# A change to a kernel

A Trainium2 kernel in raw Bass. Each change is traced through the code before it is run; then its result is given, and at the end why.

## The inputs

From the reference program:

~~~python
D_MODEL = 1024
BATCH = 1
SEQ = 256
DEPTH = 1
N_MIXERS = 2
D_RNN = 1280
LRU_BLOCKS = 16
LRU_BLOCK_W = D_RNN // LRU_BLOCKS
CONV_W = 4
LRU_C = 8.0
N_HEADS = 16
N_KV_HEADS = 4
HEAD_DIM = 64
GROUP = N_HEADS // N_KV_HEADS
WINDOW = 128
ATT_BLOCK = WINDOW
Q_DIM = N_HEADS * HEAD_DIM
KV_DIM = N_KV_HEADS * HEAD_DIM
QKV_DIM = Q_DIM + 2 * KV_DIM
N_GROUPS = 4
EXPERTS_PER_GROUP = 8
N_EXPERTS = N_GROUPS * EXPERTS_PER_GROUP
TOP_K = 2
D_EXPERT = 512
MOE_BLOCK = 128
ALPHA = (2 * DEPTH) ** 0.25
BETA = (8 * DEPTH) ** -0.25
LN_EPS = 1e-5
N_REC_LAYERS = (DEPTH + N_MIXERS - 1) // N_MIXERS
N_ATT_LAYERS = DEPTH // N_MIXERS
DEPTH_2 = 2
ALPHA_2 = (2 * DEPTH_2) ** 0.25
BETA_2 = (8 * DEPTH_2) ** -0.25
N_A = (DEPTH_2 + 1) // 2
N_B = DEPTH_2 // 2
D_FF = 2816
ML_HEADS = 4
ML_DQK = D_MODEL // (2 * ML_HEADS)
ML_DV = D_MODEL // ML_HEADS
ML_QK = ML_HEADS * ML_DQK
ML_PROJ = 2 * ML_QK + 2 * D_MODEL + 4 * ML_HEADS
CHUNK = 64
N_Q_HEADS = D_MODEL // HEAD_DIM
BLOCK = 128
def setup_inputs(seed=0):
    out = dict(first_inputs(seed))
    for name, value in second_inputs(seed + 1).items():
        if name != "x":
            out[name + "_2"] = value
    return out
def setup_inputs(seed=0):
    import zlib
    import numpy as np
    out = dict(_drawn_inputs(seed))
    spreads = {}
    factors = {'rec_conv_b': 2.821,
     'rec_b_r': 34.006,
     'rec_b_i': 26.102,
     'moe_b_group': 4.853,
     'moe_b_expert': 4.93,
     'ml_norm_g_2': 26.488,
     'at_sink_2': 31.648}
    for name, (base, spread) in spreads.items():
        noise = np.random.default_rng([zlib.crc32(name.encode()), seed]).standard_normal(out[name].shape)
        drawn = base * np.exp(spread * noise) if base else spread * noise
        out[name] = __import__('jax').numpy.asarray(drawn.astype(out[name].dtype))
    for name, factor in factors.items():
        out[name] = (out[name] * factor).astype(out[name].dtype)
    return out
~~~

## The kernel

This version passes the check below. Parts that the changes do not touch are left out, as marked.

~~~python
from contextlib import ExitStack
import numpy as np
import concourse.bass as bass
from concourse import mybir
F32 = mybir.dt.float32
F32R = mybir.dt.float32r
I32 = mybir.dt.int32
ALU = mybir.AluOpType
ACT = mybir.ActivationFunctionType
AX_X = mybir.AxisListType.X
P = 128
T = 256
TT = T // P
D = 1024
KT = D // P
HALF = 512
D_RNN, BW, CONV = 1280, 80, 4
CH = D_RNN // P
GROUPS = CH // 2
PERIOD = int(np.lcm(BW, P)) // P
def gate_tiles():
    tiles, col = [], 0
    for c in range(PERIOD):
        lo, hi, row = c * P, c * P + P, [(c, 0, P)]
        if lo % BW:
            row.append((c - 1, 0, -(-(BW - lo % BW) // 32) * 32))
        if hi % BW:
            first = (P - hi % BW) // 32 * 32
            row.append((c + 1, first, P - first))
        tiles.append([])
        for a, first, rows in row:
            tiles[c].append((a, first, rows, col))
            col += rows
    return tiles, col
GATE_TILES, GATE_COLS = gate_tiles()
ALPHA = 2.0 ** 0.25
EPS = 1e-5
NG, EPG, NE = 4, 8, 32
C = 64
SLOTS = 2 * T
BLOCKS = T // C
ALPHA_2 = 4.0 ** 0.25
FF, FSTEP = 2816, 256
NSTEP = FF // FSTEP
MLH, DQK, DV = 4, 128, 256
NH, HD, NKV = 16, 64, 4
WINDOW = 128
NEG = -1e30
UNIT = 2048
RING = 12
N_LN = 8
WARM = (0, 8)
SPLIT_NORMS = (1, 3, 4, 6)
NORM_AFTER = (2, 4, 5, 7)
class Own:
    def __init__(self, eng, sem):
        self.eng, self.sem, self.n = eng, sem, 0
    def did(self, ins):
        ins.then_inc(self.sem, 1)
        self.n += 1
        return self.n
    def then(self, ins):
        self.eng.wait_ge(self.sem, self.did(ins))
def build(nc, A, out):
    ctx = ExitStack()
    with ctx:
        def sb(name, shape, dt=F32):
            return ctx.enter_context(nc.sbuf_tensor(name, shape, dt))
        def sem(name):
            return ctx.enter_context(nc.semaphore(name))
        ring = sb("ring", [P, RING, UNIT])
        arena_at = nc.sbuf_base
        arena = sb("arena", [P, 6 * UNIT])
        split = [[nc.alloc_sbuf_tensor_at(f"split_{kind}_{part}", [P, UNIT], F32R,
                                          offset=arena_at + (2 * j + i) * UNIT * 4)
                  for i, part in enumerate(("hi", "lo"))] for j, kind in enumerate("gud")]
        x_tok = sb("x_tok", [P, TT, D])
        xT = sb("xT", [P, KT, T])
        parts_at = nc.sbuf_base
        x_parts = sb("x_parts", [P, 2 * KT * T])
        x_hi, x_lo = [nc.alloc_sbuf_tensor_at(f"x_{part}", [P, KT, T], F32R, offset=parts_at + i * KT * T * 4)
                      for i, part in enumerate(("hi", "lo"))]
        h_hi = sb("h_hi", [P, 2, 2, T], F32R)
        h_lo = sb("h_lo", [P, 2, 2, T], F32R)
        work = sb("work", [P, 4 * T])
        silu = work[:, 0:2 * T].rearrange("p (a t) -> p a t", a=2)
        h_raw = work[:, 2 * T:].rearrange("p (a t) -> p a t", a=2)
        gb_row = sb("gb_row", [P, 2, D])
        ident = sb("ident", [P, P])
        upper = sb("upper", [P, P])
        lower = sb("lower", [P, P])
        strict = sb("strict", [P, P])
        ones = sb("ones", [P, P])
        misc_raw = sb("misc_raw", [8 * CH, P])
        misc = sb("misc", [P, 8 * CH])
        ng_raw = sb("ng_raw", [KT, P])
        ngT = sb("ngT", [P, KT])
        stats = sb("stats", [P, 2, 2, 6])
        mean_var = sb("mean_var", [P, 2, 2])
        rstd = sb("rstd", [P, 2])
        var_eps = sb("var_eps", [P, 2])
        neg_half = sb("neg_half", [P, 8])
        bank = [ctx.enter_context(nc.psum_tensor(f"bank{i}", [P, HALF], F32)) for i in range(8)]
        landed = [sem(f"landed{i}") for i in range(RING)]
        s_x, s_misc, s_gbrow, s_out = sem("s_x"), sem("s_misc"), sem("s_gbrow"), sem("s_out")
        consts, own_dve, own_pool = sem("consts"), sem("own_dve"), sem("own_pool")
        unit = lambda n: ring[:, n % RING, :]
        rec_w_in = A["rec_w_in"][0].rearrange("(k p) n -> p k n", p=P)
# ... lines 109 to 112 left out
        UR = 3 * GROUPS
        UA = 2 * RING
        UM = 6 * NE
        def unit_view(n, k):
            return unit(n).rearrange("p (k n) -> p k n", k=k)
        recA_used = sem("recA_used")
        block = ctx.enter_context(nc.Block())
        G = {}
        for name in ("ln_in", "ln_var", "ln_rstd", "ln_half", "ln_tr", "ln_evac", "ln_lo"):
            G[name] = sem(name)
        r = {n: sem("rec_" + n) for n in ("gelu", "x_sb", "conv", "ri_mm", "tanh", "sqrt",
                                          "t", "y", "const", "q")}
        buf = lambda a: [arena[:, a + g * 512:a + g * 512 + 512].rearrange("p (b t) -> p b t", b=2)
# ... lines 126 to 130 left out
        lam_q = sb("lam_q", [P, 12, CH])
        mo = {n: sem("moe_" + n) for n in (
            "logit", "e1", "e2", "exp1", "exp2", "assign", "rank", "pos", "gath", "gath_ev", "start", "xe",
            "ha", "hb", "silu", "h", "tr", "hT", "y", "ysb", "h0", "diag", "rows", "rows_sb", "sel", "comb")}
        xs = arena[:, 0:KT * 768].rearrange("p (k s) -> p k s", k=KT)
        onehot = arena[:, 6144:7168].rearrange("p (t s) -> p t s", t=TT)
# ... lines 137 to 145 left out
        RT = work
# ... lines 147 to 150 left out
        def rt(a, *shape):
            n = int(np.prod(shape))
            v = RT[:, a:a + n]
            if len(shape) == 2:
                return v.rearrange("p (a b) -> p a b", b=shape[1])
            if len(shape) == 3:
                return v.rearrange("p (a b c) -> p a b c", b=shape[1], c=shape[2])
            return v
# ... lines 159 to 180 left out
        def sync_program(sp):
# ... lines 182 to 213 left out
            def first_free(slot):
                if slot >= UR - RING:
                    sp.wait_ge(recA_used, slot + 1)
                    sp.sem_inc(landed[slot], 16)
                elif slot < UR - RING - 1:
                    sp.wait_ge(recA_used, RING + slot + 1)
                else:
                    sp.wait_ge(G["ln_in"], 2 * TT)
# ... lines 222 to 225 left out
                    def free(j, p=p):
                        if j < 4:
                            sp.wait_ge(mo["ha"] if j < 2 else mo["hb"], 2 * it + p - 1)
                        else:
                            sp.wait_ge(mo["y"], 2 * it + p - 1)
                    expert_loads(2 * it + p, p, free)
            sp.wait_ge(mo["start"], 1)
            over = sp.value_load(start_i[0:1, NE:NE + 1])
            with sp.If(over > C):
                overflow_loads(sp)
            later_loads(sp)
            rows = out[0].rearrange("(t p) d -> t p d", p=P)
            for t in range(TT):
                for hf in range(2):
                    h = slice(hf * HALF, (hf + 1) * HALF)
                    sp.wait_ge(G["ln_half"], 4 * (N_LN - 1) + 2 * t + hf + 1)
                    sp.dma_start(rows[t][:, h], x_tok[:, t, h]).then_inc(s_out, 16)
            sp.wait_ge(s_out, 64)
        in2 = [A["ffn_w_in_2"][l, i].rearrange("(k p) n -> p k n", p=P) for l in range(2) for i in range(2)]
        out2 = [A["ffn_w_out_2"][l, i].rearrange("(k p) d -> p k d", p=P) for l in range(2) for i in range(2)]
        ml_in = A["ml_w_in_2"][0].rearrange("(k p) n -> p k n", p=P)
        ml_out = A["ml_w_out_2"][0].rearrange("(k p) d -> p k d", p=P)
        at_in = A["at_w_in_2"][0].rearrange("(k p) n -> p k n", p=P)
        at_out = A["at_w_out_2"][0].rearrange("(k p) d -> p k d", p=P)
        f_lo = [sem(f"ffn_lo_{k}") for k in "gud"]
        f_hi = [sem(f"ffn_hi_{k}") for k in "gud"]
        f_mm = [sem(f"ffn_mm_{k}") for k in "gud"]
        f_silu, f_h, f_hhi, f_hlo = sem("ffn_silu"), sem("ffn_h"), sem("ffn_hhi"), sem("ffn_hlo")
        mx_tr, mx_act, mx_dve = sem("mix_turned"), sem("mix_act"), sem("mix_dve")
        ml = {n: sem("ml_" + n) for n in ("gp", "af", "l", "logf", "cum", "diag", "q", "k", "v", "o", "qs", "ks", "vs",
                                          "os", "b", "mask", "s", "nm", "exp", "p", "tr", "pt", "h", "h3", "ve", "rs",
                                          "y", "param", "exp0")}
        at = {n: sem("at_" + n) for n in ("k", "v", "q", "ka", "kd", "vd", "qa", "qd", "s", "nm", "p", "tr", "pt", "o",
                                          "ds", "sum", "oe", "iota")}
        FIRST = UA + UM
        units = []
        at_unit = {}
        def add_ffn(f):
            at_unit["f", f] = FIRST + len(units)
            order = [(0, 0), (1, 0)]
            for s_ in range(NSTEP - 1):
                order += [(0, s_ + 1), (1, s_ + 1), (2, s_)]
            order += [(2, NSTEP - 1)]
            for kind, s_ in order:
                at_unit["f", f, kind, s_] = FIRST + len(units)
                if kind < 2:
                    src, k = in2[f][:, :, kind * FF + s_ * FSTEP:kind * FF + (s_ + 1) * FSTEP], KT
                else:
                    src, k = out2[f][:, 2 * s_:2 * s_ + 2, :], 2
                units.append((k, src, (f_lo[kind], NSTEP * f + s_ + 1)))
        def add_columns(name, w, c, used, n):
            for j in range(2):
                at_unit[name, n + j] = FIRST + len(units)
                units.append((4, w[:, 4 * j:4 * j + 4, c * 512:(c + 1) * 512], used))
            return n + 2
        def add_rows(name, w, n, L):
            for j in range(4):
                at_unit[name, n + j] = FIRST + len(units)
                units.append((2, w[:, 2 * j:2 * j + 2, :], (G["ln_in"], 4 * L + 4)))
        add_ffn(0)
        n_ = 0
        for c_, used_ in enumerate(((ml["q"], 2), (ml["k"], 2), (ml["v"], 2), (ml["v"], 4), (ml["o"], 2), (ml["o"], 4))):
            n_ = add_columns("ml", ml_in, c_, used_, n_)
        add_rows("ml", ml_out, n_, 3)
# ... lines 290 to 296 left out
        def unit_used(n):
            if n < FIRST:
                e, j = (n - UA) // 6, (n - UA) % 6
                return (mo["ha"] if j < 2 else mo["hb"] if j < 4 else mo["y"]), e + 1
            return units[n - FIRST][2]
        def later_loads(sp):
            for n in range(FIRST, FIRST + len(units)):
                k, src, _ = units[n - FIRST]
                sp.wait_ge(*unit_used(n - RING))
                sp.dma_start(unit_view(n, k), src).then_inc(landed[n % RING], 16)
        def here(eng, n):
            eng.wait_ge(landed[n % RING], 16 * (n // RING + 1))
        ov = {n: sem("ov_" + n) for n in ("load", "xe", "h", "silu", "hm", "tr", "hT", "y", "ysb", "sel", "comb")}
        def each_overflow(eng):
            with eng.Fori(1, BLOCKS) as b:
                with eng.Fori(0, NE) as e:
                    yield (b - 1) * NE + e, b, e
        def overflow_loads(sp):
            sp.wait_ge(mo["y"], NE)
            for n, b, e in each_overflow(sp):
                sp.wait_ge(ov["y"], n + 1)
                for j in range(6):
                    w = (w1, w3)[j % 2] if j < 4 else w2
                    k0, kn = (4 * (j // 2), 4) if j < 4 else (2 * (j - 4), 2)
                    src = w[bass.ds(e, 1), :, k0:k0 + kn, :].rearrange("e p k f -> (e p) k f")
                    sp.dma_start(unit_view(j, kn), src).then_inc(ov["load"], 16)
        def pool_program(pool):
# ... lines 324 to 336 left out
            nc.gpsimd.iota(iota_s[:], pattern=[[1, SLOTS]], base=0, channel_multiplier=0,
                           allow_small_or_imprecise_dtypes=True).then_inc(consts, 1)
            for j in range(2):
                pool.wait_ge(consts, 6 + j)
                nc.gpsimd.iota(slot_p[64 * j:64 * j + 64, :], pattern=[[0, 1]], base=0, channel_multiplier=1,
                               allow_small_or_imprecise_dtypes=True).then_inc(consts, 1)
            pool.wait_ge(consts, 8)
            nc.gpsimd.iota(i_8m, pattern=[[1, EPG]], base=-64, channel_multiplier=0,
                           allow_small_or_imprecise_dtypes=True).then_inc(consts, 1)
            pool.dma_start(misc_raw[0:CONV * CH, :], A["rec_conv_w"][0].rearrange("k (n p) -> (k n) p", p=P)).then_inc(s_misc, 16)
            for j, name in enumerate(("rec_conv_b", "rec_b_r", "rec_b_i", "rec_lambda")):
# ... lines 348 to 366 left out
        def norm_pool(pool, L):
            g_src, b_src, s = (A["ln_g"], A["ln_b"], L) if L < 2 else (A["ln_g_2"], A["ln_b_2"], L - 2)
            gs = g_src.rearrange("l s d -> (l s) d")[s:s + 1, :]
            bs = b_src.rearrange("l s d -> (l s) d")[s:s + 1, :]
            if L > 0:
                pool.wait_ge(G["ln_half"], 4 * L)
            pool.dma_start(gb_row[:, 0, :], gs.broadcast_to((P, D))).then_inc(s_gbrow, 16)
            pool.dma_start(gb_row[:, 1, :], bs.broadcast_to((P, D))).then_inc(s_gbrow, 16)
            for t in range(TT):
                pool.wait_ge(G["ln_var"], 2 * L + t + 1)
                nc.gpsimd.tensor_tensor(rstd[:, t:t + 1], var_eps[:, t:t + 1], neg_half[:, 0:1], ALU.pow) \
                    .then_inc(G["ln_rstd"], 1)
        def norm_dve(dve, own, L, alpha):
            def residual(t, hf):
                dve.wait_ge(G["ln_in"], 4 * L + 2 * t + hf + 1)
                v = x_tok[:, t, hf * HALF:(hf + 1) * HALF]
                own.then(nc.vector.scalar_tensor_tensor(out=v, in0=v, scalar=alpha, in1=bank[2 * t + hf][:],
                                                        op0=ALU.mult, op1=ALU.add))
                own.did(nc.vector.bn_stats(stats[:, t, hf, :], v))
            def moments(t):
                dve.wait_ge(own_dve, own.n)
                own.then(nc.vector.bn_aggr(mean_var[:, t, :], stats[:, t, :, :].rearrange("p a b -> p (a b)")))
                nc.vector.tensor_scalar(var_eps[:, t:t + 1], mean_var[:, t, 1:2], EPS, None, ALU.add).then_inc(G["ln_var"], 1)
            def centred(t, hf):
                h = slice(hf * HALF, (hf + 1) * HALF)
                own.did(nc.vector.scalar_tensor_tensor(out=x_tok[:, t, h], in0=x_tok[:, t, h], scalar=mean_var[:, t, 0:1],
                                                       in1=gb_row[:, 0, h], op0=ALU.subtract, op1=ALU.mult))
            def scaled(t, hf):
                h = slice(hf * HALF, (hf + 1) * HALF)
                dve.wait_ge(own_dve, own.n)
                dve.wait_ge(G["ln_rstd"], 2 * L + t + 1)
                nc.vector.scalar_tensor_tensor(out=x_tok[:, t, h], in0=x_tok[:, t, h], scalar=rstd[:, t:t + 1],
                                               in1=gb_row[:, 1, h], op0=ALU.mult, op1=ALU.add).then_inc(G["ln_half"], 1)
# ... lines 400 to 422 left out
        def turned(t, b):
            return bank[4 + 2 * t + b][:].rearrange("p (k j) -> p k j", k=4)
        def norm_evac_act(act, L):
            to = x_hi if L in SPLIT_NORMS else xT
            for t in range(TT):
                for b in range(2):
                    act.wait_ge(G["ln_tr"], 4 * L + 2 * t + b + 1)
                    nc.scalar.activation(to[:, 4 * b:4 * b + 4, t * P:(t + 1) * P], turned(t, b), ACT.Copy).then_inc(G["ln_evac"], 1)
        def keep_warm(pe, n):
            for i in range(n):
                nc.tensor.matmul(bank[7][:, 0:P], ident[:], ident[:], start=True, stop=True)
        def norm_pe(pe, L):
            for t in range(TT):
                keep_warm(pe, WARM[t])
                for k in range(KT):
                    if k % 4 == 0:
                        pe.wait_ge(G["ln_half"], 4 * L + 2 * t + k // 4 + 1)
                    i = nc.tensor.transpose(bank[4 + 2 * t + k // 4][:, (k % 4) * P:(k % 4 + 1) * P],
                                            x_tok[:, t, k * P:(k + 1) * P], ident[:])
                    if k % 4 == 3:
                        i.then_inc(G["ln_tr"], 1)
        def xT_ready(pe, L):
            pe.wait_ge(G["ln_evac"], 4 * (L + 1))
# ... lines 446 to 457 left out
        GATE_PIECES = 2 * len(pieces)
        def columns(n, o):
            for b in range(2):
                for k in range(KT):
                    i = nc.tensor.matmul(o[:, b * T:(b + 1) * T], unit_view(n, KT)[:, k, b * P:(b + 1) * P],
                                         xT[:, k, :], start=(k == 0), stop=(k == KT - 1))
            i.then_inc(recA_used, 1)
# ... lines 465 to 530 left out
        def rec_act(act):
            for b in (0, 2):
                act.wait_ge(s_xT0, b + 1)
                nc.scalar.activation(xT[:, 2 * b:2 * b + 2, :], bank[b][:].rearrange("p (a t) -> p a t", a=2), ACT.Copy).then_inc(s_xT0b, 1)
            for g in range(GROUPS):
                act.wait_ge(recA_used, g + 1)
# ... lines 537 to 540 left out
            for g in range(GROUPS + 2):
                if g < GROUPS:
# ... lines 543 to 547 left out
                    nc.scalar.activation(xp[g % 2][:, :, CONV - 1:], bank[(GROUPS + g) % 2][:].rearrange("p (b t) -> p b t", b=2),
                                         ACT.Copy).then_inc(r["x_sb"], 1)
                if g >= 2:
                    q = g - 2
# ... lines 552 to 636 left out
        def moe_pe(pe):
# ... lines 638 to 650 left out
            nc.tensor.matmul(bank[2][:, 0:NE], ones[:], A12[:, 0, :], start=True, stop=False)
            nc.tensor.matmul(bank[2][:, 0:NE], ones[:], A12[:, 1, :], start=False, stop=True).then_inc(mo["rank"], 1)
            pe.wait_ge(mo["pos"], 1)
            for k in range(KT):
# ... lines 655 to 666 left out
            def hidden(e, p, count):
                pe.wait_ge(mo["xe"], e + 1)
                for k in range(KT):
                    for j in range(2):
                        n = 6 * p + 2 * (k // 4) + j
                        if k % 4 == 0:
                            pe.wait_ge(landed[n], count)
                        i = nc.tensor.matmul(bank[4 + p][64 * j:64 * j + 64, :], xe[p][:, k, :], unit_view(n, 4)[:, k % 4, :],
                                             start=(k == 0), stop=(k == KT - 1))
                    if k % 4 == 3:
                        i.then_inc(mo["ha"] if k < 4 else mo["hb"], 1)
            def down(e, p, count):
                pe.wait_ge(mo["hT"], e + 1)
                for k in range(4):
                    n = 6 * p + 4 + k // 2
                    if k % 2 == 0:
                        pe.wait_ge(landed[n], count)
                    for j in range(2):
                        i = nc.tensor.matmul(bank[6][64 * j:64 * j + 64, :], hT_e[p][:, k, :],
                                             unit_view(n, 2)[:, k % 2, j * HALF:(j + 1) * HALF], start=(k == 0), stop=(k == 3))
                i.then_inc(mo["y"], 1)
            def turn(e, p):
                pe.wait_ge(mo["h"], e + 1)
                for k in range(4):
                    i = nc.tensor.transpose(bank[7][:, k * P:(k + 1) * P], h_e[:, k * P:(k + 1) * P], ident[:])
                i.then_inc(mo["tr"], 1)
            def combine(e, p, first=False, last=False):
                pe.wait_ge(mo["ysb"], e + 1)
                pe.wait_ge(mo["sel"], e + 1)
                for t in range(TT):
                    for j in range(2):
                        i = nc.tensor.matmul(bank[2 * t + j][:], pick_e[p][64 * j:64 * j + 64, t * P:(t + 1) * P],
                                             y_e[p][64 * j:64 * j + 64, :], start=first, stop=last, skip_group_check=True)
                        if last:
                            i.then_inc(G["ln_in"], 1)
                if not last:
                    i.then_inc(mo["comb"], 1)
# ... lines 704 to 751 left out
        def moe_dve(dve, own):
# ... lines 753 to 764 left out
            def first_max(dst, values, vmax, n):
                for t in range(TT):
                    own.did(nc.vector.scalar_tensor_tensor(out=dst[:, t, :], in0=values[:, t, :], scalar=vmax[:, t:t + 1],
                                                           in1=i_8m[:, 0:n], op0=ALU.is_ge, op1=ALU.mult))
                dve.wait_ge(own_dve, own.n)
                th(nc.vector.tensor_reduce(v_m, dst, AX_X, ALU.min))
                for t in range(TT):
                    own.did(nc.vector.tensor_scalar(dst[:, t, :], dst[:, t, :], v_m[:, t:t + 1], None, ALU.is_equal))
                dve.wait_ge(own_dve, own.n)
# ... lines 774 to 843 left out
            def select(e, p):
                at_e = place[:, 0, e:e + 1] if isinstance(e, int) else place[:, 0, bass.ds(e, 1)]
                nc.vector.scalar_tensor_tensor(out=pick_e[p], in0=rows_b[:, 0, :], scalar=at_e, in1=rows_b[:, 2, :],
                                               op0=ALU.is_equal, op1=ALU.mult).then_inc(own_sel, 1)
                nc.vector.scalar_tensor_tensor(out=sel_tmp, in0=rows_b[:, 1, :], scalar=at_e, in1=rows_b[:, 3, :],
                                               op0=ALU.is_equal, op1=ALU.mult).then_inc(own_sel, 1)
            def select_sum(p, s):
                nc.vector.tensor_tensor(pick_e[p], pick_e[p], sel_tmp, ALU.add).then_inc(s, 1)
            def expert(e, p, first=False):
                if not first:
                    dve.wait_ge(mo["comb"], e - 1)
                select(e, p)
                dve.wait_ge(own_sel, 2 * e + 2)
                select_sum(p, mo["sel"])
                dve.wait_ge(mo["silu"], e + 1)
                nc.vector.tensor_tensor(h_e[64:128, :], sil_e[64:128, :], bank[4 + p][64:128, :], ALU.mult).then_inc(mo["h"], 1)
                dve.wait_ge(mo["tr"], e + 1)
                nc.vector.tensor_copy(hT_e[p], bank[7][:].rearrange("p (k c) -> p k c", k=4)[:, :, C:]).then_inc(mo["hT"], 1)
# ... lines 862 to 867 left out
            with dve.If(over > C):
                dve.wait_ge(mo["comb"], NE - 1)
                for n, b, e in each_overflow(dve):
# ... lines 871 to 877 left out
                    select_sum(0, ov["sel"])
                    dve.wait_ge(ov["silu"], n + 1)
                    nc.vector.tensor_tensor(h_e[64:128, :], sil_e[64:128, :], bank[4][64:128, :], ALU.mult).then_inc(ov["hm"], 1)
                    dve.wait_ge(ov["tr"], n + 1)
                    nc.vector.tensor_copy(hT_e[0], bank[7][:].rearrange("p (k c) -> p k c", k=4)[:, :, C:]).then_inc(ov["hT"], 1)
            ffn_first_dve(dve, 0)
        def moe_act(act):
# ... lines 885 to 888 left out
            for k in range(0, KT, 2):
                act.wait_ge(mo["gath"], k + 1)
                nc.scalar.activation(xs[:, k, 0:SLOTS], bank[k][:], ACT.Copy).then_inc(mo["gath_ev"], 1)
            def gate(e, p):
                act.wait_ge(mo["hb"], e + 1)
                nc.scalar.activation(sil_e[64:128, :], bank[4 + p][0:64, :], ACT.Silu).then_inc(mo["silu"], 1)
            def keep(e, p, first=False):
                act.wait_ge(mo["y"], e + 1)
                if not first:
                    act.wait_ge(mo["comb"], e - 1)
                nc.scalar.activation(y_e[p], bank[6][:], ACT.Copy).then_inc(mo["ysb"], 1)
            gate(0, 0)
            gate(1, 1)
            keep(0, 0, True)
            gate(2, 0)
            keep(1, 1, True)
            gate(3, 1)
            keep(2, 0)
# ... lines 907 to 912 left out
            with act.If(over > C):
                act.wait_ge(mo["comb"], NE - 1)
                for n, b, e in each_overflow(act):
                    act.wait_ge(ov["h"], n + 2)
                    nc.scalar.activation(sil_e[64:128, :], bank[4][0:64, :], ACT.Silu).then_inc(ov["silu"], 1)
                    act.wait_ge(ov["y"], n + 2)
                    act.wait_ge(ov["comb"], n + 1)
                    nc.scalar.activation(y_e[0], bank[6][:], ACT.Copy).then_inc(ov["ysb"], 1)
        def moe_pool(pool, own):
            pool.wait_ge(mo["start"], 1)
            pool.wait_ge(mo["gath_ev"], KT)
            def pick(e, p):
                at = pool.value_load(start_i[0:1, bass.ds(e, 1)] if not isinstance(e, int) else start_i[0:1, e:e + 1],
                                     min_val=0, max_val=SLOTS)
                nc.gpsimd.tensor_copy(xe[p], xs[:, :, bass.ds(at, C)]).then_inc(mo["xe"], 1)
            pick(0, 0)
            pick(1, 1)
            with pool.Fori(1, NE // 2) as it:
                for p in range(2):
                    pool.wait_ge(mo["hb"], 2 * it + p - 1)
                    pick(2 * it + p, p)
            over = pool.value_load(start_i[0:1, NE:NE + 1])
            with pool.If(over > C):
                pool.wait_ge(mo["hb"], NE)
                for n, b, e in each_overflow(pool):
                    pool.wait_ge(ov["h"], n + 1)
                    at = pool.value_load(start_i[0:1, bass.ds(e, 1)], min_val=0, max_val=SLOTS)
                    nc.gpsimd.tensor_copy(xe[0], xs[:, :, bass.ds(at + C * b, C)]).then_inc(ov["xe"], 1)
        pairs = ((0, 0), (0, 1), (1, 0))
        xp_ = (x_hi, x_lo)
        hp_ = (h_hi, h_lo)
        def slots(f):
            return (split[1], split[0], split[2]) if f == 2 else (split[0], split[1], split[2])
        def place_of(f, kind, s_):
            return slots(f)[0 if kind == 2 and s_ == NSTEP - 1 else kind]
        def up_bank(kind, s_):
            return bank[kind if s_ == 0 else 4 + 2 * (s_ % 2) + kind]
        def slot_free(act, f, kind, s_):
            if kind == 2 and s_ == NSTEP - 1:
                act.wait_ge(f_mm[0], NSTEP * (f + 1))
            elif kind == 2 and s_ > 0:
                act.wait_ge(f_mm[2], (NSTEP - 2) * f + s_)
            elif s_ > 0:
                act.wait_ge(f_mm[kind], NSTEP * f + s_)
            elif f > 0 and kind > 0:
                act.wait_ge(G["ln_in"], 4 * (NORM_AFTER[f - 1] + 1))
            elif f > 0:
                act.wait_ge(f_mm[1], NSTEP * f)
        def split_act(act, f, kind, s_):
            n = at_unit["f", f, kind, s_]
            here(act, n)
            slot_free(act, f, kind, s_)
            nc.scalar.activation(place_of(f, kind, s_)[0][:], unit(n), ACT.Copy).then_inc(f_hi[kind], 1)
        def split_dve(dve, f, kind, s_):
            n = at_unit["f", f, kind, s_]
            dve.wait_ge(f_hi[kind], NSTEP * f + s_ + 1)
            hi, lo = place_of(f, kind, s_)
            nc.vector.tensor_tensor(lo[:], unit(n), hi[:].bitcast(F32), ALU.subtract) \
                .then_inc(f_lo[kind], 1)
        def ffn_first_act(act, f):
            split_act(act, f, 0, 0)
        def ffn_first_dve(dve, f):
            split_dve(dve, f, 0, 0)
        def ffn_act(act, f):
            split_act(act, f, 1, 0)
            for s_ in range(NSTEP):
                c = NSTEP * f + s_
                act.wait_ge(f_mm[0], c + 1)
                if c:
                    act.wait_ge(f_h, c)
                nc.scalar.activation(silu, up_bank(0, s_)[:].rearrange("p (a t) -> p a t", a=2),
                                     ACT.Silu).then_inc(f_silu, 1)
                split_act(act, f, *((0, s_ + 1) if s_ < NSTEP - 1 else (2, s_)))
                act.wait_ge(f_h, c + 1)
                nc.scalar.activation(h_hi[:, s_ % 2], h_raw, ACT.Copy).then_inc(f_hhi, 1)
                if s_ < NSTEP - 1:
                    split_act(act, f, 1, s_ + 1)
                    split_act(act, f, 2, s_)
        def ffn_dve(dve, f):
            split_dve(dve, f, 1, 0)
            for s_ in range(NSTEP):
                c = NSTEP * f + s_
                split_dve(dve, f, *((0, s_ + 1) if s_ < NSTEP - 1 else (2, s_)))
                dve.wait_ge(f_silu, c + 1)
                dve.wait_ge(f_mm[1], c + 1)
                if c:
                    dve.wait_ge(f_hhi, c)
                    dve.wait_ge(f_hlo, c)
                nc.vector.scalar_tensor_tensor(out=h_raw, in0=silu, scalar=0.5,
                                               in1=up_bank(1, s_)[:].rearrange("p (a t) -> p a t", a=2),
                                               op0=ALU.mult, op1=ALU.mult).then_inc(f_h, 1)
                dve.wait_ge(f_hhi, c + 1)
                nc.vector.tensor_tensor(h_lo[:, s_ % 2], h_raw, h_hi[:, s_ % 2].bitcast(F32), ALU.subtract).then_inc(f_hlo, 1)
                if s_ < NSTEP - 1:
                    split_dve(dve, f, 1, s_ + 1)
                    split_dve(dve, f, 2, s_)
        def ffn_pe(pe, f, L):
            n_split = SPLIT_NORMS.index(L)
            def up_first():
                pe.wait_ge(f_lo[0], NSTEP * f + 1)
                w_hi, w_lo = place_of(f, 0, 0)
                for low in range(2):
                    for m in range(2):
                        for k in range(KT):
                            if m == 0 and k % 4 == 0:
                                if low:
                                    pe.wait_ge(G["ln_lo"], 4 * n_split + 2 * (k // 4) + 2)
                                else:
                                    pe.wait_ge(G["ln_evac"], 4 * L + 3 + k // 4)
                            at = slice(k * FSTEP + m * P, k * FSTEP + (m + 1) * P)
                            for w, x in ((w_hi, x_lo),) if low else ((w_hi, x_hi), (w_lo, x_hi)):
                                i = nc.tensor.matmul(up_bank(0, 0)[:, m * T:(m + 1) * T], w[:, at], x[:, k, :],
                                                     start=(not low and m == 0 and k == 0 and w is w_hi),
                                                     stop=(low == 1 and k == KT - 1), skip_group_check=True)
                i.then_inc(f_mm[0], 1)
            def up(kind, s_, c):
                pe.wait_ge(f_lo[kind], c + 1)
                for m in range(2):
                    for k in range(KT):
                        for j, (a, b) in enumerate(pairs):
                            w = place_of(f, kind, s_)[a][:, k * FSTEP + m * P:k * FSTEP + (m + 1) * P]
                            i = nc.tensor.matmul(up_bank(kind, s_)[:, m * T:(m + 1) * T], w, xp_[b][:, k, :],
                                                 start=(k == 0 and j == 0), stop=(k == KT - 1 and j == 2))
                i.then_inc(f_mm[kind], 1)
            def down(s_, c, first=False):
                weights = place_of(f, 2, s_)
                pe.wait_ge(f_hlo, c + 1)
                pe.wait_ge(f_lo[2], c + 1)
                for t in range(TT):
                    for k in range(2):
                        for j, (a, b) in enumerate(pairs):
                            for hf in range(2):
                                w = weights[b][:, k * D + hf * HALF:k * D + (hf + 1) * HALF]
                                i = nc.tensor.matmul(bank[2 * t + hf][:], hp_[a][:, s_ % 2, k, t * P:(t + 1) * P], w,
                                                     start=(first and k == 0 and j == 0), stop=False)
                i.then_inc(f_mm[2], 1)
            def down_last():
                for t in range(TT):
                    for hf in range(2):
                        for s_ in (NSTEP - 2, NSTEP - 1):
                            weights = place_of(f, 2, s_)
                            if t == 0 and hf == 0:
                                pe.wait_ge(f_hlo, NSTEP * f + s_ + 1)
                                pe.wait_ge(f_lo[2], NSTEP * f + s_ + 1)
                            for k in range(2):
                                for j, (a, b) in enumerate(pairs):
                                    w = weights[b][:, k * D + hf * HALF:k * D + (hf + 1) * HALF]
                                    i = nc.tensor.matmul(bank[2 * t + hf][:], hp_[a][:, s_ % 2, k, t * P:(t + 1) * P], w,
                                                         start=False, stop=(s_ == NSTEP - 1 and k == 1 and j == 2))
                        i.then_inc(G["ln_in"], 1)
            base = NSTEP * f
# ... lines 1064 to 1084 left out
        MS = sb("ml_small", [P, 192])
# ... lines 1086 to 1097 left out
        def ms(a, *shape):
            n = int(np.prod(shape))
            v = MS[:, a:a + n]
            return v.rearrange("p (a b) -> p a b", b=shape[1]) if len(shape) == 2 else \
                v.rearrange("p (a b c) -> p a b c", b=shape[1], c=shape[2]) if len(shape) == 3 else v
        gp = MS[:, 0:32].rearrange("p (t d w h) -> p t d w h", t=TT, d=2, w=2)
# ... lines 1104 to 1113 left out
        AS = sb("at_small", [P, 192])
# ... lines 1115 to 1120 left out
        ML_U = lambda n: at_unit["ml", n]
# ... lines 1122 to 1129 left out
            def heads(u0, banks, s):
                for j in range(2):
                    here(pe, ML_U(u0 + j))
                for h in range(MLH):
                    for k in range(KT):
                        w = unit_view(ML_U(u0 + k // 4), 4)[:, k % 4, h * P:(h + 1) * P]
                        i = nc.tensor.matmul(bank[banks[h // 2]][:, (h % 2) * T:(h % 2) * T + T], w, xT[:, k, :],
                                             start=(k == 0), stop=(k == KT - 1))
                    if h % 2:
                        i.then_inc(s, 1)
            def rows(u0, banks, s, free):
                for hf in range(2):
                    for j in range(2):
                        here(pe, ML_U(u0 + 2 * hf + j))
                    for t in range(TT):
                        if free and free[2 * hf + t]:
                            pe.wait_ge(*free[2 * hf + t])
                        for k in range(KT):
                            w = unit_view(ML_U(u0 + 2 * hf + k // 4), 4)[:, k % 4, :]
                            i = nc.tensor.matmul(bank[banks[2 * hf + t]][:], xT[:, k, t * P:(t + 1) * P], w,
                                                 start=(k == 0), stop=(k == KT - 1))
                        i.then_inc(s, 1)
# ... lines 1152 to 1174 left out
            def scores(h):
                for t in range(TT):
                    i = nc.tensor.matmul(bank[2 + h % 2][:, t * T:(t + 1) * T], q_T[:, h, t * P:(t + 1) * P], k_T[:, h, :],
                                         start=True, stop=True)
                i.then_inc(ml["s"], 1)
# ... lines 1180 to 1219 left out
        def ml_act(act):
# ... lines 1221 to 1224 left out
            for j in range(2):
                act.wait_ge(ml["q"], j + 1)
                nc.scalar.activation(q_T[:, 2 * j:2 * j + 2, :], bank[1 + j][:].rearrange("p (a t) -> p a t", a=2),
                                     ACT.Copy).then_inc(ml["qs"], 1)
            for j in range(4):
                hf, t = j // 2, j % 2
                act.wait_ge(ml["o"], j + 1)
                nc.scalar.activation(o_t[:, t, hf * HALF:(hf + 1) * HALF], bank[2 + j][:], ACT.Tanh, scale=0.5).then_inc(ml["os"], 1)
            def exps(h):
                act.wait_ge(ml["nm"], h + 1)
                for t in range(TT):
                    for d in range(2):
                        nc.scalar.activation(Wb[h % 2][:, t, d, :], Wb[h % 2][:, t, d, :], ACT.Exp,
                                             bias=n_m[h % 2][:, t, d:d + 1])
                nc.scalar.activation(floor[h % 2], floor[h % 2], ACT.Exp).then_inc(ml["exp"], 1)
            exps(0)
            exps(1)
            for h in range(MLH):
                act.wait_ge(ml["tr"], h + 1)
                nc.scalar.activation(p_T[h % 2], bank[4][:].rearrange("p (s j) -> p s j", s=TT), ACT.Copy).then_inc(ml["pt"], 1)
                if h + 2 < MLH:
                    exps(h + 2)
# ... lines 1247 to 1357 left out
        def ml_pool(pool, own):
            own.did(nc.gpsimd.memset(mask, 0.0))
            pool.wait_ge(own_pool, own.n)
            nc.gpsimd.affine_select(out=mask[:, 0, :], in_=mask[:, 0, :], compare_op=ALU.is_ge, fill=NEG, base=P,
                                    pattern=[[-1, 3 * P]], channel_multiplier=1).then_inc(ml["mask"], 1)
            nc.gpsimd.affine_select(out=mask[:, 1, :], in_=mask[:, 1, :], compare_op=ALU.is_ge, fill=NEG, base=-P,
                                    pattern=[[1, 3 * P]], channel_multiplier=-1).then_inc(ml["mask"], 1)
            for h in range(MLH):
                pool.wait_ge(ml["ve"], h + 1)
                nc.gpsimd.tensor_tensor(rs4, ve4, neg_half[:, 0:TT], ALU.pow).then_inc(ml["rs"], 1)
# ... lines 1368 to 1370 left out
        NSB = 3
# ... lines 1372 to 1377 left out
        AT_U = lambda n: at_unit["at", n]
# ... lines 1379 to 1405 left out
            def scores(h):
                if h == 0:
                    pe.wait_ge(at["ka"], 1)
                    pe.wait_ge(at["kd"], 1)
                c, r0, g = h // 2, (h % 2) * HD, h // 4
                pe.wait_ge(at["qa"] if c // 2 % 2 == 0 else at["qd"], c // 4 + 1)
                for t in range(TT):
                    i = nc.tensor.matmul(bank[h % 2][:, t * T:(t + 1) * T], qa_T[r0:r0 + HD, c, t * P:(t + 1) * P],
                                         ka_T[r0:r0 + HD, g, :], start=True, stop=True)
                i.then_inc(at["s"], 1)
# ... lines 1416 to 1428 left out
            def mix(h):
                g = h // 4
                pe.wait_ge(at["pt"], h + 1)
                if h % 4 == 0 and g >= 2:
                    pe.wait_ge(at["oe"], g - 1)
                ob = bank[4 + g % 2][:].rearrange("p (t h d) -> p t h d", t=TT, h=4)
                for t in range(TT):
                    for s_ in range(TT):
                        i = nc.tensor.matmul(ob[:, t, h % 4, :], pa_T[h % 2][:, s_, t * P:(t + 1) * P],
                                             va_t[:, s_, g * HD:(g + 1) * HD], start=(s_ == 0), stop=(s_ == 1))
                i.then_inc(at["o"], 1)
# ... lines 1440 to 1449 left out
        def at_act(act):
            act.wait_ge(at["k"], 1)
            nc.scalar.activation(ka_T[:, 0:2, :], bank[0][:].rearrange("p (a t) -> p a t", a=2), ACT.Copy).then_inc(at["ka"], 1)
            for j in (0, 2):
                act.wait_ge(at["q"], j + 1)
                nc.scalar.activation(qa_T[:, 2 * j:2 * j + 2, :], bank[3 + j][:].rearrange("p (a t) -> p a t", a=2), ACT.Copy) \
                    .then_inc(at["qa"], 1)
            def evac(h):
                act.wait_ge(at["tr"], h + 1)
                if h >= 2:
                    act.wait_ge(at["o"], h - 1)
                nc.scalar.activation(pa_T[h % 2], bank[2 + h % 2][:].rearrange("p (s j) -> p s j", s=TT), ACT.Copy).then_inc(at["pt"], 1)
            for h in range(NH):
                act.wait_ge(at["nm"], h + 1)
# ... lines 1464 to 1493 left out
            def finish(g):
                dve.wait_ge(at["sum"], g + 1)
                h4 = slice(4 * g, 4 * g + 4)
                th(nc.vector.tensor_tensor(a_rec[:, :, h4], a_sum[:, :, h4], a_ds[:, :, h4], ALU.add))
                th(nc.vector.reciprocal(a_rec[:, :, h4], a_rec[:, :, h4]))
                dve.wait_ge(at["o"], 4 * g + 4)
                for t in range(TT):
                    i = nc.vector.tensor_tensor(o_tok[:, t, g * 256:(g + 1) * 256].rearrange("p (h d) -> p h d", h=4),
                                                bank[4 + g % 2][:, t * T:(t + 1) * T].rearrange("p (h d) -> p h d", h=4),
                                                a_rec[:, t, h4].unsqueeze(2).broadcast_to((P, 4, HD)), ALU.mult)
                i.then_inc(at["oe"], 1)
# ... lines 1505 to 1530 left out
        def at_pool(pool, own):
            nc.gpsimd.iota(dist, pattern=[[-1, 3 * P]], base=P, channel_multiplier=1,
                           allow_small_or_imprecise_dtypes=True).then_inc(at["iota"], 1)
        @block.tensor
        def _(pe):
# ... lines 1536 to 1594 left out
        def _(sp):
            sync_program(sp)
        @block.gpsimd
        def _(pool):
            pool_program(pool)
_INS = ['x', 'rec_w_in', 'rec_conv_w', 'rec_conv_b', 'rec_w_r', 'rec_b_r', 'rec_w_i', 'rec_b_i', 'rec_lambda',
# ... lines 1601 to 1603 left out
def kernel(**inputs):
# ... lines 1605 to 1610 left out
    for name in _INS:
        a = _np.ascontiguousarray(inputs[name])
        arrays[f"in_{name}_dram"] = a
        args[name] = nc.dram_tensor(f"in_{name}_dram", a.shape, _mybir.dt.from_np(a.dtype), kind="ExternalInput").ap()
    out = nc.dram_tensor("out_0_dram", (1, T, D), F32, kind="ExternalOutput").ap()
# ... lines 1616 to 1619 left out
~~~

## The check

Each version is built for the chip and then run in the instruction-level simulator with its race detector on. The run must end, and the outputs must be finite and agree with the reference within bounds. A version can fail by a data race, a semaphore race, a deadlock, NaN or inf, wrong values, a read of memory that it has not written, or a refusal by the build. The simulator fills memory that was never written with NaN and refuses most reads of bytes that still belong to an earlier tile.

## Change 1, to the kernel above

~~~diff
--- before.py
+++ after.py
@@ -78,8 +78,8 @@
         xT = sb("xT", [P, KT, T])
         parts_at = nc.sbuf_base
         x_parts = sb("x_parts", [P, 2 * KT * T])
-        x_hi, x_lo = [nc.alloc_sbuf_tensor_at(f"x_{part}", [P, KT, T], F32R, offset=parts_at + i * KT * T * 4)
-                      for i, part in enumerate(("hi", "lo"))]
+        x_both = nc.alloc_sbuf_tensor_at("x_both", [P, KT, 2, T], F32R, offset=parts_at)
+        x_hi, x_lo = x_both[:, :, 0, :], x_both[:, :, 1, :]
         h_hi = sb("h_hi", [P, 2, 2, T], F32R)
         h_lo = sb("h_lo", [P, 2, 2, T], F32R)
         work = sb("work", [P, 4 * T])
@@ -250,6 +250,7 @@
         f_lo = [sem(f"ffn_lo_{k}") for k in "gud"]
         f_hi = [sem(f"ffn_hi_{k}") for k in "gud"]
         f_mm = [sem(f"ffn_mm_{k}") for k in "gud"]
+        f_gpart, f_gsum, f_upart, f_usum = sem("ffn_gpart"), sem("ffn_gsum"), sem("ffn_upart"), sem("ffn_usum")
         f_silu, f_h, f_hhi, f_hlo = sem("ffn_silu"), sem("ffn_h"), sem("ffn_hhi"), sem("ffn_hlo")
         mx_tr, mx_act, mx_dve = sem("mix_turned"), sem("mix_act"), sem("mix_dve")
         ml = {n: sem("ml_" + n) for n in ("gp", "af", "l", "logf", "cum", "diag", "q", "k", "v", "o", "qs", "ks", "vs",
@@ -939,14 +940,13 @@
                     at = pool.value_load(start_i[0:1, bass.ds(e, 1)], min_val=0, max_val=SLOTS)
                     nc.gpsimd.tensor_copy(xe[0], xs[:, :, bass.ds(at + C * b, C)]).then_inc(ov["xe"], 1)
         pairs = ((0, 0), (0, 1), (1, 0))
-        xp_ = (x_hi, x_lo)
         hp_ = (h_hi, h_lo)
         def slots(f):
             return (split[1], split[0], split[2]) if f == 2 else (split[0], split[1], split[2])
         def place_of(f, kind, s_):
             return slots(f)[0 if kind == 2 and s_ == NSTEP - 1 else kind]
-        def up_bank(kind, s_):
-            return bank[kind if s_ == 0 else 4 + 2 * (s_ % 2) + kind]
+        def up_bank(kind, m):
+            return bank[4 + 2 * kind + m]
         def slot_free(act, f, kind, s_):
             if kind == 2 and s_ == NSTEP - 1:
                 act.wait_ge(f_mm[0], NSTEP * (f + 1))
@@ -974,37 +974,58 @@
         def ffn_first_dve(dve, f):
             split_dve(dve, f, 0, 0)
         def ffn_act(act, f):
+            def second_part(kind, to, s):
+                for m in range(2):
+                    i = nc.scalar.activation(to[:, m, :], up_bank(kind, m)[:, T:2 * T], ACT.Copy)
+                i.then_inc(s, 1)
             split_act(act, f, 1, 0)
             for s_ in range(NSTEP):
                 c = NSTEP * f + s_
                 act.wait_ge(f_mm[0], c + 1)
                 if c:
                     act.wait_ge(f_h, c)
-                nc.scalar.activation(silu, up_bank(0, s_)[:].rearrange("p (a t) -> p a t", a=2),
-                                     ACT.Silu).then_inc(f_silu, 1)
+                if s_ > 0:
+                    second_part(0, silu, f_gpart)
+                else:
+                    nc.scalar.activation(silu, bank[0][:].rearrange("p (a t) -> p a t", a=2), ACT.Silu).then_inc(f_silu, 1)
                 split_act(act, f, *((0, s_ + 1) if s_ < NSTEP - 1 else (2, s_)))
+                if s_ > 0:
+                    act.wait_ge(f_gsum, c - f)
+                    nc.scalar.activation(silu, silu, ACT.Silu).then_inc(f_silu, 1)
+                act.wait_ge(f_mm[1], c + 1)
+                if c:
+                    act.wait_ge(f_hhi, c)
+                    act.wait_ge(f_hlo, c)
+                second_part(1, h_raw, f_upart)
+                if s_ < NSTEP - 1:
+                    split_act(act, f, 1, s_ + 1)
                 act.wait_ge(f_h, c + 1)
                 nc.scalar.activation(h_hi[:, s_ % 2], h_raw, ACT.Copy).then_inc(f_hhi, 1)
                 if s_ < NSTEP - 1:
-                    split_act(act, f, 1, s_ + 1)
                     split_act(act, f, 2, s_)
         def ffn_dve(dve, f):
+            def add_first_part(kind, to, s):
+                for m in range(2):
+                    i = nc.vector.tensor_tensor(to[:, m, :], up_bank(kind, m)[:, 0:T], to[:, m, :], ALU.add)
+                i.then_inc(s, 1)
             split_dve(dve, f, 1, 0)
             for s_ in range(NSTEP):
                 c = NSTEP * f + s_
+                if s_ > 0:
+                    dve.wait_ge(f_gpart, c - f)
+                    add_first_part(0, silu, f_gsum)
                 split_dve(dve, f, *((0, s_ + 1) if s_ < NSTEP - 1 else (2, s_)))
+                dve.wait_ge(f_upart, c + 1)
+                add_first_part(1, h_raw, f_usum)
                 dve.wait_ge(f_silu, c + 1)
-                dve.wait_ge(f_mm[1], c + 1)
-                if c:
-                    dve.wait_ge(f_hhi, c)
-                    dve.wait_ge(f_hlo, c)
-                nc.vector.scalar_tensor_tensor(out=h_raw, in0=silu, scalar=0.5,
-                                               in1=up_bank(1, s_)[:].rearrange("p (a t) -> p a t", a=2),
+                dve.wait_ge(f_usum, c + 1)
+                nc.vector.scalar_tensor_tensor(out=h_raw, in0=silu, scalar=0.5, in1=h_raw,
                                                op0=ALU.mult, op1=ALU.mult).then_inc(f_h, 1)
+                if s_ < NSTEP - 1:
+                    split_dve(dve, f, 1, s_ + 1)
                 dve.wait_ge(f_hhi, c + 1)
                 nc.vector.tensor_tensor(h_lo[:, s_ % 2], h_raw, h_hi[:, s_ % 2].bitcast(F32), ALU.subtract).then_inc(f_hlo, 1)
                 if s_ < NSTEP - 1:
-                    split_dve(dve, f, 1, s_ + 1)
                     split_dve(dve, f, 2, s_)
         def ffn_pe(pe, f, L):
             n_split = SPLIT_NORMS.index(L)
@@ -1021,18 +1042,25 @@
                                     pe.wait_ge(G["ln_evac"], 4 * L + 3 + k // 4)
                             at = slice(k * FSTEP + m * P, k * FSTEP + (m + 1) * P)
                             for w, x in ((w_hi, x_lo),) if low else ((w_hi, x_hi), (w_lo, x_hi)):
-                                i = nc.tensor.matmul(up_bank(0, 0)[:, m * T:(m + 1) * T], w[:, at], x[:, k, :],
+                                i = nc.tensor.matmul(bank[0][:, m * T:(m + 1) * T], w[:, at], x[:, k, :],
                                                      start=(not low and m == 0 and k == 0 and w is w_hi),
                                                      stop=(low == 1 and k == KT - 1), skip_group_check=True)
                 i.then_inc(f_mm[0], 1)
             def up(kind, s_, c):
                 pe.wait_ge(f_lo[kind], c + 1)
+                if kind == 0 and s_ > 1:
+                    pe.wait_ge(f_gsum, c - f - 1)
+                if kind == 1 and s_ > 0:
+                    pe.wait_ge(f_usum, c)
+                w_hi, w_lo = place_of(f, kind, s_)
                 for m in range(2):
+                    o = up_bank(kind, m)
                     for k in range(KT):
-                        for j, (a, b) in enumerate(pairs):
-                            w = place_of(f, kind, s_)[a][:, k * FSTEP + m * P:k * FSTEP + (m + 1) * P]
-                            i = nc.tensor.matmul(up_bank(kind, s_)[:, m * T:(m + 1) * T], w, xp_[b][:, k, :],
-                                                 start=(k == 0 and j == 0), stop=(k == KT - 1 and j == 2))
+                        at = slice(k * FSTEP + m * P, k * FSTEP + (m + 1) * P)
+                        nc.tensor.matmul(o[:], w_hi[:, at], x_both[:, k].rearrange("p a t -> p (a t)"),
+                                         start=(k == 0), stop=False, skip_group_check=True)
+                        i = nc.tensor.matmul(o[:, 0:T], w_lo[:, at], x_hi[:, k, :], start=False, stop=(k == KT - 1),
+                                             skip_group_check=True)
                 i.then_inc(f_mm[kind], 1)
             def down(s_, c, first=False):
                 weights = place_of(f, 2, s_)
~~~

### Trace

1. The hunks in order.
 - `x_both` [P, KT, 2, T] in F32R replaces the separate `x_hi` and `x_lo` tensors at `parts_at`. The two names become strided views.
 - Four semaphores are added: `f_gpart`, `f_gsum`, `f_upart`, `f_usum`.
 - `xp_` is dropped, and `up_bank(kind, m)` becomes `bank[4 + 2 * kind + m]`: gate 4 and 5, up 6 and 7.
 - `ffn_act` copies the second PSUM halves into `silu` or `h_raw`, does Silu in place, and moves `split_act(act, f, 1, s_ + 1)` earlier.
 - `ffn_dve` adds the first halves in place and moves `split_dve(dve, f, 1, s_ + 1)` earlier.
 - `ffn_pe` puts the first gate in `bank[0]`. `up` makes a 512-wide matmul against hi and lo together, then a 256-wide one for `w_lo`.

2. Layout. `x_both` takes 8*2*256*4 = 16384 bytes per partition, exactly `x_parts` (2*8*256*4). Row k holds hi at columns 0..255 and lo at 256..511. `x_both[:, k].rearrange("p a t -> p (a t)")` is therefore 512 contiguous elements. Evacuation writes `x_hi[:, 4*b:4*b+4, t*P:(t+1)*P]` through the view; `up_first` reads `x[:, k, :]`. The low writer in `norm_dve` is left out, but its name still reaches the new bytes. `x_hi` now spreads over both halves of `x_parts`. Could it hit an old mixer alias? Its ACT write waits `ln_tr`, which follows `ln_half`, hence the mixer's final `ln_in`. Printed order covers it; alias definitions are left out.

3. The wide matmul. Output `o[:]` is 512 fp32, one 2 KiB bank, and the moving side is 512 columns, the limit the Trainium skill gives. At k=0 `start=True` clears the bank's bits and writes all 512 columns. The narrow matmul then adds to columns 0..255. For k=1..7 both add. First half: w_hi*x_hi + w_lo*x_hi; second half: w_hi*x_lo. Their sum is the old three pairs. The second half never gets `stop`. The Trainium skill says `last_mm` has no observable effect on hardware, and both calls carry `skip_group_check=True`. Whether the builder checks reads further is not shown.

4. Are banks 4..7 free on first use? They were transpose outputs. `up_first` waits `ln_evac` to 4L+4 and `ln_lo` to 4*n_split+4, so the ACT evacuations are done, as are the low parts counted by `ln_lo`, before `f_mm[0]`. `up(1, 0)` into 6 and 7 and `up(0, 1)` into 4 and 5 come later if the left-out loop follows the unit order. `bank[0]` for gate 0 is read by ACT Silu; `down(0, first)` overwrites it after `f_hlo`, which follows `f_h` and `f_silu`. Closed.

5. Bank reuse. For f=0, s_=2: `f_gsum >= c - f - 1` = 1, the DVE sum of step 1. For f=1, s_=2: c=13, wait 11; f=0 gave ten and step 1 the eleventh. Correct. At s_=10, f=0: wait 9, the sum of step 9. For kind 1: `f_usum >= c`, eleven increments per f; s_=1, f=0 waits 1; f=1, s_=1 waits 12. Each sum follows the ACT copies of both banks, since DVE waits `f_gpart` or `f_upart`. So no PE write overlaps ACT or DVE reads, nor do ACT and DVE read one bank together.

6. Increment only on the second of two instructions. `second_part` and `add_first_part` raise once, on m=1. The Trainium skill states ScalarE and VectorE queues are strict FIFO, and the update fires on completion of the last one. It also warns a dependent read on the same engine is not safe without a wait. Are there such reads? DVE `scalar_tensor_tensor` reading `h_raw` waits `f_usum, c + 1`, its own semaphore. ACT's in-place Silu waits `f_gsum`, which follows its copies. Both close.

7. `silu` across steps. ACT overwrites it at s_ after `f_h >= c`, so the DVE multiply of step s_-1 has read it. DVE adds after `f_gpart >= c - f`; ACT Silu after `f_gsum`; DVE multiplies after `f_silu >= c + 1`. At s_=0 the old path writes it once, with no gpart or gsum raised, matching `c - f` counts.

8. `h_raw` now has ACT as first writer. At c>0, ACT waits `f_hhi >= c` and `f_hlo >= c`, so its own read and the DVE subtract are finished. Then `f_upart`, DVE add, `f_usum`, multiply, `f_h`, ACT `h_hi`, `f_hhi`, DVE `h_lo`. What about `work` as MoE routing scratch at c=0? ACT first waits `f_mm[1] >= 1`; that needs `f_lo[1]`, raised by DVE in `ffn_dve` after its routing and norm. Other readers of the scratch precede that norm through combine and `ln_in`. Closed.

9. Deadlock test, f=0, s_=1. ACT: `f_mm[0] >= 2`, `f_h >= 1`, gpart, then `split_act(0, 2)`, whose `f_mm[0] >= 2` already holds. DVE: gpart, gsum, then `split_dve(0, 2)`. ACT: gsum, Silu, `f_mm[1] >= 2`, `f_hhi` and `f_hlo >= 1`, upart, `split_act(1, 2)` (`f_mm[1] >= 2` holds). DVE: upart, usum, multiply, `split_dve(1, 2)` after `f_hi[1]`. ACT: `f_h >= 2`, `h_hi`, `split_act(2, 1)` needing `f_mm[2] >= 1`, the down of step 0. That down needs `f_hlo` and `f_lo[2]` from step 0, already issued. PE up for step 1 needs splits issued in step 0 and `f_usum >= 1`, from step 0. No cycle.

10. Last trip, s_=10, f=0. `split_act(2, 10)` waits `f_mm[0] >= 11`, already met, and goes into the gate slot. `f_h`, `f_hhi`, `f_hlo` reach 11, and `down_last` waits 11. Its PE order then protects bank 7 from the following `keep_warm`: `f_hlo` follows usum and upart. The left-out PE loop could hold further waits, but f_h of a step depends on no later up.

11. `h_hi[:, s_ % 2]` at s_ must follow down(s_-2). ACT ran `split_act(2, s_-1)` in the previous trip, which waits `f_mm[2]` for that down. The moved split keeps this. For `h_lo`, DVE waits on `f_hhi` after it.

12. Operands. DVE add has one PSUM input and one SBUF input, legal. ACT reads PSUM and writes fp32 SBUF. F32R writers of `x_hi` keep their dtype through the view. The visible semaphores, new ones included, stay below the 256 on the core, of which some are reserved. In-place output and input are the same pattern, so no partial overlap.

13. Weighing. No fault was reached. The riskiest new access is PE overwriting banks 4 and 5 while halves await collection; `pe.wait_ge(f_gsum, c - f - 1)` closes it, and `f_usum` does so for 6 and 7. Residual doubt is the unstopped half and left-out uses of `x_hi` and `x_lo`. The forecast is that the version passes.

Verdict before the run: it passes the check (chance of passing: 84 in 100).

### Result

The version passed the check. It also gave the right result on a Trainium2 chip.

## Why change 1 passed

A near version deadlocked:

~~~text
DeadlockException: Deadlock detected!
simulate(): machine quiescent with 48 timeline(s) still parked — deadlock:
  core 0 I-1008: parked on SemWait { wait: SyncWait { sync_type: semaphore, id: 175, ant_name: Some("ffn_gsum"), wait_mode: sem_ge_imm, wait_value: Some(2), wait_reg: None }, receive_overhead_ns: 29 }
  core 0 I-1025: parked on DeviceA
~~~

From that version to this one:

~~~diff
--- before.py
+++ after.py
@@ -1050,5 +1050,5 @@
                 pe.wait_ge(f_lo[kind], c + 1)
                 if kind == 0 and s_ > 1:
-                    pe.wait_ge(f_gsum, c - f)
+                    pe.wait_ge(f_gsum, c - f - 1)
                 if kind == 1 and s_ > 0:
                     pe.wait_ge(f_usum, c)
~~~

The likeliest break is the reuse of banks 4 and 5. `up(0, s_, c)` overwrites them with `start=(k == 0)`, while ACT copies the second halves and DVE adds the first halves. DVE raises `f_gsum` once for each `s_ > 0`, ten times per f, and only after `f_gpart`. The sum of step s_-1 is therefore count 10f + s_-1. With c = 11f + s_ this equals `c - f - 1`, the value in the passing line. At f=0, s_=2 it is 1.

The near version waited for `c - f`, which is 2 there. That is the sum of step 2 itself. That sum needs `f_gpart`, which ACT raises after `f_mm[0]` reaches 3, and that increment comes from the very matmuls standing behind the wait.

The message shows `ffn_gsum` parked with `wait_value: Some(2)`, likely the PE's wait in `up`; it names no engine. The rule comes from the code: a wait before overwriting a buffer must name the previous use's release or an increment that follows it, not the release that the new write enables. For banks 6 and 7 `f_usum` counts from step 0, eleven per f, so plain `c` is right.

The trace in hindsight. The forecast was right. Step 5 decided it: it recounted `f_gsum` as 1 at f=0, s_=2, 11 at f=1, s_=2 and 9 at f=0, s_=10, and all three agree with the code. Step 9 followed the f=0, s_=1 trip through ACT and DVE without a cycle.



Steps 2, 4, 8 and 10 rest partly on left-out lines: the low-part writer, the order of the PE calls, the aliases of `work`. The pass settles for this build and simulator the doubt of step 3 about the half without `stop`, and the chip gave the right result as well.

To carry over. When a change folds a result out of reused PSUM banks and the next matmul waits on that fold, count the increments per pass, including the first trip that raises none, and check that the awaited value is the previous trip's, not that of the trip the matmul begins.
